# A change to a kernel

A Trainium2 kernel in raw Bass. Each change is traced through the code before it is run; then its result is given, and at the end why.

## The inputs

From the reference program:

~~~python
D_MODEL = 1024
BATCH = 1
SEQ = 256
DEPTH = 2
CHUNK = 64
Q_BLOCK = 128
ROPE_THETA = 500000.0
HEAD_DIM = 64
MLA_HEADS = 8
DIFF_HEADS = 4
FOX_HEADS = 4
D_MIX = (MLA_HEADS + DIFF_HEADS + FOX_HEADS) * HEAD_DIM
MLA_Q_RANK = 384
MLA_KV_RANK = 256
MLA_NOPE = 64
MLA_ROPE = 32
MLA_V = HEAD_DIM
DIFF_QK = HEAD_DIM // 2
DIFF_V = HEAD_DIM
DIFF_ROT = DIFF_QK // 4
DIFF_W = DIFF_HEADS * HEAD_DIM
FOX_W = FOX_HEADS * HEAD_DIM
IN_SPLITS = (MLA_Q_RANK, MLA_KV_RANK, MLA_ROPE,
             DIFF_W, DIFF_W, DIFF_W,
             FOX_W, FOX_W, FOX_W, FOX_HEADS)
IN_COLS = MLA_Q_RANK + MLA_KV_RANK + MLA_ROPE + 3 * DIFF_W + 3 * FOX_W + FOX_HEADS
N_EXPERTS = 16
N_GROUPS = 4
GROUP_SIZE = N_EXPERTS // N_GROUPS
TOP_K = 2
D_EXPERT = 512
DEEPNORM_ALPHA = (2 * DEPTH) ** 0.25
DEEPNORM_BETA = (8 * DEPTH) ** -0.25
LN_EPS = 1e-5
RMS_EPS = 1e-6
NEG_INF = -1e30
F32 = jnp.float32
D_FF = 2816
FFN_RESIDUAL = 0.5
SSD_HEADS = 16
SSD_HEAD_DIM = 64
SSD_GROUPS = 2
WINDOW = 128
def setup_inputs(seed=0):
    out = dict(first_inputs(seed))
    for name, value in second_inputs(seed + 1).items():
        if name != "x":
            out[name + "_2"] = value
    return out
def setup_inputs(seed=0):
    import zlib
    import numpy as np
    out = dict(_drawn_inputs(seed))
    spreads = {}
    factors = {'mla_q_norm_g': 8.0,
     'mla_kv_norm_g': 3.213,
     'diff_lam_k1': 3.323,
     'diff_subln_g': 2.715,
     'mem_norm_2': 7.332,
     'mem_knorm_2': 8.0,
     'ssd_conv_b_2': 3.858,
     'attn_bqkv_2': 4.569,
     'attn_qnorm_2': 7.84,
     'attn_knorm_2': 8.0,
     'attn_sinks_2': 18.825,
     'attn_bo_2': 4.142,
     'xattn_norm_2': 8.0,
     'xattn_qnorm_2': 8.0}
    for name, (base, spread) in spreads.items():
        noise = np.random.default_rng([zlib.crc32(name.encode()), seed]).standard_normal(out[name].shape)
        drawn = base * np.exp(spread * noise) if base else spread * noise
        out[name] = jnp.asarray(drawn.astype(out[name].dtype))
    for name, factor in factors.items():
        out[name] = (out[name] * factor).astype(out[name].dtype)
    return out
~~~

## The kernel

This version passes the check below. Parts that the changes do not touch are left out, as marked.

~~~python
from collections import Counter, namedtuple
from dataclasses import dataclass
from contextlib import ExitStack
import math
import numpy as np
import concourse.bass as bass
from concourse import mybir
F32 = mybir.dt.float32
F32R = mybir.dt.float32r
I32 = mybir.dt.int32
ACT = mybir.ActivationFunctionType
ALU = mybir.AluOpType
AXX = mybir.AxisListType.X
D, T, DEPTH, HD = 1024, 256, 2, 64
F, NE, FE = 2816, 16, 512
CW = 2048
NS, NR = 3, 3
# ... lines 18 to 46 left out
    hi = (np.asarray(x, np.float32).view(np.uint32) & 0xFFFFF000).view(np.float32)
# ... lines 48 to 108 left out
    return sum(c for _, c in ROWS[stage])
def plan_moving(K, N, wide=512):
    out = []
    for n0 in range(0, N, wide):
# ... lines 113 to 116 left out
            out.append((n0, w, k0, min(per, kt - k0)))
    return out
def pack_moving(W, wide=512):
# ... lines 120 to 125 stand in the diff
    return np.stack([g, u], axis=1).reshape(-1)
def pack_down(W, f):
    return W[f * 128:(f + 2) * 128].reshape(2, 128, -1).transpose(1, 0, 2).reshape(-1)
# ... lines 129 to 142 left out
def pack_experts(G, U, W):
    nf = FE // 128
    return [pack_quad(G[f // nf], U[f // nf], f % nf - f % 2, f % 2) if kind == "gu" else pack_down(W[f // nf], f % nf)
            for kind, f in plan_experts()]
def sizes_moving(K, N, wide=512):
    return [w * n for _, w, _, n in plan_moving(K, N, wide)]
WZ = 352
STREAM = []
# ... lines 151 to 157 stand in the diff
           ("ssd_xbc", [CW] * 6), ("ssd_z", sizes_moving(D, D + 16, WZ)), ("pool_in", sizes_moving(D, D)),
           ("pool_w", [CW]), ("out_pool", sizes_moving(D, D)), ("out_ssd", sizes_moving(D, D)),
           ("xwq0", sizes_moving(D, D)), ("xwo0", sizes_moving(D, D)), ("ffn20", [CW] * len(plan_gated(F // 128))),
           ("ffn11", [CW] * len(plan_gated(F // 128))), ("wkv", sizes_moving(D, 512)), ("wq1", sizes_moving(D, 512)), ("wq2", sizes_moving(D, 512)),
           ("wo_1", sizes_moving(512, D)), ("wo_2", sizes_moving(512, D)),
           ("xwq1", sizes_moving(D, D)), ("xwo1", sizes_moving(D, D)), ("ffn21", [CW] * len(plan_gated(F // 128)))]
def pack_weights(i):
    out = {}
    for l in range(DEPTH):
# ... lines 167 to 170 left out
        for n in ("dq", "dk"):
            cols[n] = cols[n].reshape(D, 4, 2, 32).transpose(0, 2, 1, 3).reshape(D, 256)
        for n in ("fq", "fk"):
            cols[n] = cols[n].reshape(D, 2, 2, 64).transpose(0, 2, 1, 3).reshape(D, 256)
        w_in = np.concatenate([cols[n] for n in IN_ORDER], axis=1)
# ... lines 176 to 182 stand in the diff
            wi = i[n + "_wi_2"][l]
            out[f"{n}{l}"] = pack_gated(wi[:, :F], wi[:, F:], i[n + "_wo_2"][l])
        out[f"xwq{l}"] = pack_moving(i["xattn_wq_2"][l])
        out[f"xwo{l}"] = pack_moving(i["xattn_wo_2"][l])
    out["mem_wkv"] = pack_moving(i["mem_wkv_2"])
# ... lines 188 to 191 left out
    even, odd = x[:, 0::2].reshape(D, 768), x[:, 1::2].reshape(D, 768)
# ... lines 193 to 239 left out
Mark = namedtuple("Mark", "sem value")
# ... lines 241 to 246 left out
class Clerk:
# ... lines 248 to 254 left out
    def tick(self, *keys, sem=None, by=1):
        sem = sem or self.name
        self.n[sem] += by
        for key in keys:
            self.K.at[key] = Mark(sem, self.n[sem])
        return self.K.sem[sem], by
# ... lines 261 to 263 left out
    def need(self, *keys):
        out = []
        for key in keys:
            if key is None or self.dry:
                continue
            if isinstance(key, list):
                out += self.need(*key)
                continue
            sem, value = key if isinstance(key, Mark) else self.K.at[key]
            if value > self.seen.get(sem, 0):
                self.seen[sem] = value
                out.append((self.K.sem[sem], value))
        return out
    def end(self, stage):
        self.K.at["end", stage, self.name] = self.last
    def chunk(self, name):
        i = self.chunks
        assert self.K.chunks[i][0] == name, (self.K.chunks[i], name)
        self.chunks += 1
        return i
# ... lines 284 to 289 left out
        after = Counter(c.n)
# ... lines 291 to 331 left out
    for _ in steps:
# ... lines 333 to 355 left out
def bc(ap, axis, n):
    ap = ap.unsqueeze(axis)
    shape = list(ap.shape)
    shape[axis] = n
    return ap.broadcast_to(shape)
def r3(ap, b):
    return ap.rearrange("p (a b) -> p a b", b=b)
def even_odd(ap, w):
    return ap.rearrange("p (s b d) -> p b s d", b=2, d=w)
PAIRS = [(0, 1), (2, 3)]
# ... lines 366 to 373 left out
class Kernel:
    def __init__(self, nc, ctx, d):
        self.nc, self.d = nc, d
        def sb(name, n, dt=F32):
            return ctx.enter_context(nc.sbuf_tensor(name, [128, n], dt))
        self.stage = [sb(f"stage{i}", CW // 2) for i in range(2 * NS)]
        self.hi = [sb(f"hi{i}", CW, F32R) for i in range(NR)]
        self.lo = [sb(f"lo{i}", CW, F32R) for i in range(NR)]
        self.thi = sb("thi", 8 * T, F32R)
        self.tlo = sb("tlo", 8 * T, F32R)
# ... lines 384 to 397 left out
        self.bank = [ctx.enter_context(nc.psum_tensor(f"bank{i}", [128, 512], F32)) for i in range(8)]
        names = ("pe", "act", "dve", "pool", "hi", "lo", "used", *(f"ld{i}" for i in range(2 * NS)),
                 "d_const", "d_mask", "d_x", "d_x1", "d_rw", "d_row", "d_ln", "d_late", "d_out")
        self.sem = {n: ctx.enter_context(nc.semaphore("s_" + n)) for n in names}
        self.at = {}
        self.ident = self.c("ident")
# ... lines 404 to 431 left out
    def room(self, at, n, count=None):
        if count is None:
            return self.scr[:, at:at + n]
        return [self.scr[:, at + i * n:at + (i + 1) * n] for i in range(count)]
# ... lines 436 to 446 left out
    def split_act(self, a, c):
        i = c.splits
        c.splits += 1
        if i >= len(self.chunks):
            return
        n = self.chunks[i][2]
        for p, (x, y) in enumerate(((0, n // 2), (n // 2, n))):
            for w in c.need(("ld", i, p), ("used", i - NR) if i >= NR else None):
                a.wait_ge(*w)
            a.activation(self.hi[i % NR][:, x:y], self.stage[(2 * i + p) % (2 * NS)][:, :y - x], ACT.Copy).then_inc(
                *c.tick(("hi", i, p), sem="hi"))
    def split_dve(self, v, c):
        i = c.splits
        c.splits += 1
        if i >= len(self.chunks):
            return
        n = self.chunks[i][2]
        for p, (x, y) in enumerate(((0, n // 2), (n // 2, n))):
            for w in c.need(("ld", i, p), ("hi", i, p), ("used", i - NR) if i >= NR else None):
                v.wait_ge(*w)
            v.tensor_tensor(self.lo[i % NR][:, x:y], self.stage[(2 * i + p) % (2 * NS)][:, :y - x],
                            self.hi[i % NR][:, x:y].bitcast(F32), ALU.subtract).then_inc(
                *c.tick(("lo", i, p), sem="lo"))
    def pieces(self, c, name, Kd, N, wide=512):
        kt = Kd // 128
        turn = 0
        for n0, w, k0, n in plan_moving(Kd, N, wide):
            c.chunk(name)
            yield turn, n0, w, k0 + n == kt
            turn += k0 + n == kt
    def moving_pe(self, t, c, S, name, Kd, N, ready, free, src=None, turned=False, pairs=PAIRS, wide=512, quarters=None):
        thi, tlo = src or (self.thi, self.tlo)
        np_ = len(pairs)
        kt = Kd // 128
        turn = 0
        for n0, w, k0, n in plan_moving(Kd, N, wide):
# ... lines 483 to 485 left out
            full = k0 + n == kt
# ... lines 487 to 492 left out
            def part(js, tts):
                for j in js:
                    for tt in tts:
                        xs = slice((k0 + j) * T + tt * 128, (k0 + j) * T + tt * 128 + 128)
                        ws = slice(j * w, (j + 1) * w)
# ... lines 498 to 511 left out
                m.then_inc(*c.tick(("used", i), *([(S, name, "mm", turn, 1)] if full else []), sem="used"))
            elif early:
# ... lines 514 to 517 left out
                m.then_inc(*c.tick(("used", i), *([(S, name, "mm", turn, tt) for tt in range(2)] if full else []),
                                   sem="used"))
            elif full:
                part(range(n), [0]).then_inc(*c.tick((S, name, "mm", turn, 0)))
                part(range(n), [1]).then_inc(*c.tick(("used", i), (S, name, "mm", turn, 1), sem="used"))
            else:
                part(range(n), range(2)).then_inc(*c.tick(("used", i), sem="used"))
            yield
            turn += full
    def pair_pe(self, t, c, S, name, f, bank, ready, free, turned=False):
        i = c.chunk(name)
        hi, lo = self.hi[i % NR], self.lo[i % NR]
        for x in c.need(("hi", i, 1), ("lo", i, 1), free, None if turned else ready):
            t.wait_ge(*x)
        def part(s, ks):
            out = self.bank[bank][:, s * T:(s + 1) * T]
            for k in ks:
                ws = slice((s * 8 + k) * 128, (s * 8 + k + 1) * 128)
# ... lines 536 to 547 left out
        part(1, range(8)).then_inc(*c.tick(("used", i), (S, "prod", f), sem="used"))
    def quad_pe(self, t, c, S, name, f, ready, free):
        i = c.chunk(name)
        hi, lo = self.hi[i % NR], self.lo[i % NR]
        for x in c.need(("hi", i, 1), ("lo", i, 1), free if f % 2 == 0 else None, ready):
            t.wait_ge(*x)
        for j in range(2):
            for s in range(2):
                out = self.bank[4 + (f - f % 2 + j) % 4][:, s * T:(s + 1) * T]
                for kk in range(4):
                    k = 4 * (f % 2) + kk
                    ws = slice(kk * 512 + (2 * s + j) * 128, kk * 512 + (2 * s + j + 1) * 128)
# ... lines 560 to 563 left out
        m.then_inc(*c.tick(("used", i), *([(S, "prod", f - 1), (S, "prod", f)] if f % 2 else []), sem="used"))
    def turn_pe(self, t, c, S, tag, src, kts, ready, free, b0=4, strip=None):
        strip = strip or (lambda tt, k: src(tt)[:, k * 128:(k + 1) * 128])
        for n, k0 in enumerate(range(0, kts, 2)):
            kk = min(2, kts - k0)
            bank = self.bank[b0 + n % 4]
            for w in c.need(ready, free[n]):
                t.wait_ge(*w)
            for j in range(kk):
                for tt in range(2):
                    m = t.transpose(bank[:, j * T + tt * 128:j * T + tt * 128 + 128],
                                    strip(tt, k0 + j), self.ident)
            m.then_inc(*c.tick((S, tag, "tp", n)))
    def turn_act(self, a, c, S, tag, kts, scale=None, free=None, hi=None, b0=4):
        hi = self.thi if hi is None else hi
# ... lines 579 to 590 left out
    def turn_dve(self, v, c, S, tag, kts, scale=None, free=None, hi=None, lo=None, b0=4):
        hi = self.thi if hi is None else hi
        lo = self.tlo if lo is None else lo
# ... lines 594 to 609 left out
    def turned(S, tag, kts=8):
        return [(S, tag, "lo", n) for n in range((kts + 1) // 2)]
# ... lines 612 to 626 left out
        for tt in range(2):
# ... lines 628 to 632 left out
        for tt in range(2):
# ... lines 634 to 646 left out
        for tt in range(2):
# ... lines 648 to 671 left out
        for tt in range(2):
            self.rms_act(a, c, S, ("n", tt), src[tt], 1, D, ready[tt], 64 + 8 * tt, junk)
    def rms_x_dve(self, v, c, S, src, out):
        for tt in range(2):
# ... lines 676 to 681 left out
        for tt in range(2):
# ... lines 683 to 690 left out
    def heads_pe(self, t, c, S, tag, src, n, width, ready, banks, free):
        for m, part in enumerate(self.blocks(n)):
            bank = self.bank[banks[m % len(banks)]]
            for w in c.need(ready, (S, tag, "ev", m - len(banks)) if m >= len(banks) else free[m]):
                t.wait_ge(*w)
            for j, (i, tt) in enumerate(part):
                ins = t.transpose(bank[0:width, j * 128:(j + 1) * 128], src(tt, i), self.ident)
            ins.then_inc(*c.tick((S, tag, "tp", m)))
    def heads_act(self, a, c, S, tag, n, width, dst, banks, p0=0, free=None):
        for m, part in enumerate(self.blocks(n)):
            if m % 2 == 0:
                for w in c.need((S, tag, "tp", m), free):
                    a.wait_ge(*w)
                i0 = part[0][0] * T
                a.activation(dst[p0:p0 + width, i0:i0 + len(part) * 128],
                             self.bank[banks[m % len(banks)]][0:width, :len(part) * 128], ACT.Copy).then_inc(
                    *c.tick((S, tag, "ev", m)))
    def heads_dve(self, v, c, S, tag, n, width, dst, banks, p0=0, free=None):
        for m, part in enumerate(self.blocks(n)):
            if m % 2:
                for w in c.need((S, tag, "tp", m), free):
                    v.wait_ge(*w)
                i0 = part[0][0] * T
                v.tensor_copy(dst[p0:p0 + width, i0:i0 + len(part) * 128],
                              self.bank[banks[m % len(banks)]][0:width, :len(part) * 128]).then_inc(
                    *c.tick((S, tag, "ev", m)))
    def heads(self, S, tag, n):
        return [(S, tag, "ev", m) for m in range(len(self.blocks(n)))]
# ... lines 719 to 726 left out
    def strips_act(self, a, c, S, tag, dst, bank, free=None):
# ... lines 728 to 730 left out
    def strips_dve(self, v, c, S, tag, dst, bank, free=None):
        for w in c.need((S, tag, "tp"), free):
            v.wait_ge(*w)
        v.tensor_copy(dst[:, 0:2 * T], self.bank[bank][:, :]).then_inc(*c.tick((S, tag, "ev")))
# ... lines 735 to 744 left out
    def attention_pe(self, t, c, S, units, ready, free, sc, pt, lean=False, order=None):
# ... lines 746 to 789 left out
    def attention_dve(self, v, c, S, units, pt, st2=None, lean=False, order=None):
# ... lines 791 to 858 left out
    def attention_act(self, a, c, S, units, sc, pt, order=None):
        for u, p in order or self.parts(len(units)):
# ... lines 861 to 874 left out
            elif p == 3:
                for w in c.need((S, "pT", u, 0), (S, "o", u - 2) if u > 1 else None):
                    a.wait_ge(*w)
                a.activation(pt[u % 2][:, 0:512], self.bank[4][:, :], ACT.Copy).then_inc(*c.tick((S, "pt", u, 0)))
            yield
    def gated_pe(self, t, c, S, name, plan, ready, turned, free4, free0, aside=None, quad=False):
        nf = max(f for k, f in plan if k == "gu") + 1
        for kind, f in plan:
# ... lines 883 to 900 left out
            for tt in range(2):
                for j, half in [(j, h) for h in range(2) for j in range(2)] if last else [(j, h) for j in range(2) for h in range(2)]:
                    at = ((f + j) % 4) * T + tt * 128
                    xs = slice(at, at + 128)
                    ws = slice(j * D + half * 512, j * D + half * 512 + 512)
# ... lines 906 to 911 left out
            m.then_inc(*c.tick(("used", i), (S, "down", f), (S, "sum", 1, 1), sem="used"))
# ... lines 913 to 917 left out
    def gated_act(self, a, c, S, name, plan, at, gate=False, aside=None, quad=False, factor=None):
        sil, val = self.room(at, T, 4), self.room(at + 4 * T, T, 4)
        for kind, f in plan:
# ... lines 921 to 924 left out
            for f in self.strips_then(f, quad, factor):
# ... lines 926 to 933 left out
                a.activation(self.ahi[:, sl], val[f % 4], ACT.Copy).then_inc(*c.tick((S, "ahi", f)))
            if aside:
                aside(f)
    def gated_pool(self, g, c, S, plan, at, gate, aside=None):
# ... lines 938 to 945 left out
    def gated_dve(self, v, c, S, name, plan, at, gate=False, aside=None, quad=False, factor=None):
# ... lines 947 to 975 left out
    def add_dve(self, v, c, S, name, pair_turn, bias=None, split=True):
        turn, n0, w, full = pair_turn
# ... lines 978 to 981 left out
        for tt in range(2):
# ... lines 983 to 992 left out
        for _ in self.pieces(c, name, D, D):
# ... lines 994 to 998 left out
        for tt in range(2):
# ... lines 1000 to 1017 left out
        for tt in range(2):
# ... lines 1019 to 1026 left out
    def turn_rows_pe(self, t, c, S, tag, src, ready, free):
        for tt in range(2):
            for n in range(4):
# ... lines 1030 to 1034 left out
                m.then_inc(*c.tick((S, tag, "tp", n)))
    def raw_turn_pe(self, t, c, S, before, free):
        for n in range(4):
# ... lines 1038 to 1043 left out
            m.then_inc(*c.tick((S, "n", "tp", n)))
# ... lines 1045 to 1049 left out
        for tt in range(2):
            self.half_means_dve(v, c, S, tt)
    def begin_act(self, a, c):
        for _ in range(NR - 1):
# ... lines 1054 to 1056 left out
        xs = self.mixer_rooms()["y"]
        for tt in range(2):
# ... lines 1059 to 1069 left out
    def before_mixer(self, l):
        return ("in", "lnin", self.mixer_rooms()["y"]) if l == 0 else (f"moe{l - 1}", "ln2_0", self.moe_rooms(l - 1)["y"])
    def mixer_rooms(self):
# ... lines 1073 to 1079 stand in the diff
        R["rt"] = [R["att"][1][:, 0:512], R["att"][1][:, 512:1024]]
        R["rt_late"] = [self.gb_[:, 1664:1920], self.room(at + 10240, 256)]
        R["lb"] = [proj[tt][:, 0:512] for tt in range(2)]
        R["o_mla"] = self.room(q_at, 512, 2)
        R["o_diff"] = [self.gb_[:, 1152 + 256 * tt:1408 + 256 * tt] for tt in range(2)]
# ... lines 1085 to 1087 left out
    def col(proj, tt, n):
        return proj[tt][:, IN_AT[n]:IN_AT[n] + IN_PARTS[n]]
    def mixer_units(self, l, S):
        R = self.mixer_rooms()
        qT, kT, fqT, fkT, lb = (R[n] for n in ("qT", "kT", "fqT", "fkT", "lb"))
        col = lambda tt, i: self.col(R["proj"], tt, i)
        cum = [self.st[:, 8:12], self.st[:, 12:16]]
        def unit(tt, heads, out, m, kT_, qT_, place, **kw):
            nk = 128 * (tt + 1)
            two = 2 if "lam" in kw else 1
            h0, ng = heads[0] // two, len(heads) // two
# ... lines 1099 to 1130 left out
        def vals(src, h0, two=1):
            return lambda j, k: src(k)[:, (h0 + j // two) * 64:(h0 + j // two + 1) * 64]
        units = []
        for tt, hs in ((0, range(8)), (1, range(4)), (1, range(4, 8))):
            units.append(unit(tt, list(hs), R["o_diff"], 128, kT, qT,
                              lambda h: (32 * (h // 2), 32 * (h // 2) + 32, h % 2 * T), scale=32 ** -0.5, lam=self.lam[:, 2:3],
                              ready=[(S, "dq", "ev"), (S, "dk", "ev")],
                              v=vals(lambda k: col(k, "dv"), hs[0] // 2, 2)))
        for tt in (0, 1):
            units.append(unit(tt, list(range(4)), R["o_fox"], 384, fkT, fqT,
                              lambda h: (64 * (h // 2), 64 * (h // 2) + 64, h % 2 * T), per=2, scale=0.125, shift=cum[tt],
                              ready=[(S, "fq", "ev"), (S, "fk", "ev"), (S, "cum"), (S, "lb")],
# ... lines 1143 to 1149 stand in the diff
            (2, 0), None, (2, 1), (3, 0), None, (2, 2), (3, 1), None,
            (2, 3), None, (3, 2), (2, 4), None, (3, 3), (4, 0), None, (4, 1), None, None, (3, 4), (4, 2), (4, 3), None,
            (4, 4), None, (5, 0), (5, 1), (6, 0), (5, 2), (6, 1), (5, 3), None, (6, 2), (5, 4), (7, 0), None, None, (7, 1),
            (6, 3), None, (7, 2), (6, 4), None, (7, 3), None, None, (7, 4), None, None]
    ORDER, BESIDE = placed(PLAN)
    def diff_squares_act(self, a, c, S, o):
        for tt in range(2):
            self.rms_act(a, c, S, ("dn", tt), o[tt], 4, 64, (S, "o", 2), 80 + 8 * tt, self.gb_[:, 1088:1152])
    def diff_means_dve(self, v, c, S):
        for tt in range(2):
            self.rms_dve(v, c, S, ("dn", tt), 4, 64, 1e-6, 80 + 8 * tt)
    def diff_pow(self, g, c, S):
        for tt in range(2):
            self.rms_pool(g, c, S, ("dn", tt), 4, 80 + 8 * tt)
    def diff_scaled_dve(self, v, c, l, S, o):
        lam_init = 0.8 - 0.6 * math.exp(-0.3 * l)
        for tt in range(2):
            x, col = r3(o[tt], 64), 80 + 8 * tt
            for w in c.need((S, ("dn", tt), "r")):
                v.wait_ge(*w)
            v.tensor_tensor(x, x, bc(self.st[:, col + 4:col + 8], 2, 64), ALU.mult).then_inc(*c.tick())
            for w in c.need(c.last):
# ... lines 1172 to 1181 stand in the diff
        for w in c.need("const" if l == 0 else joined(before)):
            t.wait_ge(*w)
        self.ln_turn_pe(t, c, S, "x", before, src, [None] * 4)
        x = self.turned(S, "x")
        for i, _ in enumerate(self.moving_pe(t, c, S, wi_a, D, 1024, x, [(None, None)] * 2, turned=True)):
# ... lines 1187 to 1189 left out
        two = [(6, 7)]
        def side():
# ... lines 1192 to 1204 left out
            self.turn_pe(t, c, S, "q", lambda tt: col(tt, "cq"), 3, (S, "lat", 0), [(S, "cum"), (S, "lb")], b0=6)
            yield
# ... lines 1207 to 1225 stand in the diff
            yield from self.moving_pe(t, c, S, wo_b, 512, D, ob, [ob], (self.thi[:, 4 * T:], self.tlo[:, 4 * T:]), pairs=two, quarters=0)
        mixed(self.attention_pe(t, c, S, self.mixer_units(l, S), None, [ev(wi_a, 0), ev(wi_a, 1),
# ... lines 1228 to 1237 left out
        for tt in range(2):
# ... lines 1239 to 1245 left out
        for tt in range(2):
            self.logits_pe(t, c, l, tt, 1)
        run(wo)
        c.end(S)
# ... lines 1250 to 1256 stand in the diff
        xT = R["att"][0], R["att"][1]
        for n in range(4):
            for w in c.need((S, "x", "tp", n)):
# ... lines 1260 to 1265 left out
            a.activation(self.thi[:, n * 512:(n + 1) * 512], xT[n // 2][:, n % 2 * 512:n % 2 * 512 + 512], ACT.Copy).then_inc(
                *c.tick((S, "x", "hi", n)))
        if l == 0:
            for w in c.need("masks"):
                a.wait_ge(*w)
            a.activation(self.maskr[:, :], self.room(2 * D, 640), ACT.Copy).then_inc(*c.tick())
        def proj_in(name, n_cols, c0):
            for turn, n0, w, full in self.pieces(c, name, D, n_cols):
                self.split_act(a, c)
                if full:
                    for x in c.need((S, name, "mm", turn, 0)):
                        a.wait_ge(*x)
                    a.activation(proj[0][:, c0 + n0:c0 + n0 + w], self.bank[(6 if c0 else PAIRS[turn][0])][:, :w],
                                 ACT.Copy).then_inc(*c.tick((S, name, "ev", turn, 0)))
# ... lines 1280 to 1284 left out
        for i, _ in enumerate(proj_in(wi_a, 1024, 0)):
# ... lines 1286 to 1299 left out
        def side():
# ... lines 1301 to 1321 left out
            for turn, n0, w, full in self.pieces(c, uq, 384, 768):
                self.split_act(a, c)
                for tt in range(2):
                    for x in c.need((S, uq, "mm", turn, tt)):
                        a.wait_ge(*x)
# ... lines 1327 to 1349 stand in the diff
            for _ in self.pieces(c, wo_b, 512, D):
                self.split_act(a, c)
# ... lines 1352 to 1357 left out
        for _ in self.pieces(c, wo_a, 512, D):
# ... lines 1359 to 1365 left out
    def rope(self, v, c, rt, x, H, half, cos, sin, after, *done):
        n = H * 2 * half
        t1, t2 = rt[0][:, :n], rt[1][:, :n]
        v4 = lambda y: y.rearrange("p (h s f) -> p h s f", s=2, f=half)
        co, si = (bc(bc(y, 1, 2), 1, H) for y in (cos, sin))
        x4 = x.rearrange("p h (s f) -> p h s f", s=2)
        for w in c.need(after, c.last):
            v.wait_ge(*w)
        v.tensor_tensor(v4(t1), x4, co, ALU.mult).then_inc(*c.tick())
        v.tensor_tensor(v4(t2), x4, si, ALU.mult).then_inc(*c.tick())
        for w in c.need(c.last):
            v.wait_ge(*w)
        v.tensor_tensor(x4[:, :, 0, :], v4(t1)[:, :, 0, :], v4(t2)[:, :, 1, :], ALU.subtract).then_inc(*c.tick())
        v.tensor_tensor(x4[:, :, 1, :], v4(t1)[:, :, 1, :], v4(t2)[:, :, 0, :], ALU.add).then_inc(*c.tick(*done))
# ... lines 1380 to 1386 left out
        for tt in range(2):
# ... lines 1388 to 1415 left out
            v.wait_ge(*w)
        v.tensor_scalar(ang, ang, pi, -pi, ALU.min, ALU.max).then_inc(*c.tick((S, "angle2")))
# ... lines 1418 to 1424 stand in the diff
        lam_init = 0.8 - 0.6 * math.exp(-0.3 * l)
        for w in c.need("const" if l == 0 else None):
# ... lines 1427 to 1438 left out
        rot = [(self.cos[:, tt * 20:tt * 20 + 16], self.sin[:, tt * 20:tt * 20 + 16],
                self.cos[:, tt * 20 + 16:tt * 20 + 20], self.sin[:, tt * 20 + 16:tt * 20 + 20]) for tt in range(2)]
        def proj_in(name, n_cols, c0):
            for turn, n0, w, full in self.pieces(c, name, D, n_cols):
                self.split_dve(v, c)
                if full:
                    for x in c.need((S, name, "mm", turn, 1)):
                        v.wait_ge(*x)
                    v.tensor_copy(proj[1][:, c0 + n0:c0 + n0 + w], self.bank[(7 if c0 else PAIRS[turn][1])][:, :w]).then_inc(
# ... lines 1448 to 1459 left out
        for i, _ in enumerate(proj_in(wi_a, 1024, 0)):
# ... lines 1461 to 1485 left out
        def side():
# ... lines 1487 to 1515 left out
            for b in range(2):
                v.scalar_tensor_tensor(r3(R["lb"][b], T)[0:4], bc(self.bank[7][0:4, 0:T], 1, 2), -8.0,
                                       bc(self.ident[0:4, 2 * b:2 * b + 2], 2, T), ALU.mult, ALU.mult).then_inc(
                    *c.tick((S, "lb")))
            self.turn_dve(v, c, S, "q", 3, hi=self.ahi, lo=self.alo, b0=6)
# ... lines 1521 to 1558 stand in the diff
            for turn, n0, w, full in self.pieces(c, wo_b, 512, D):
                self.split_dve(v, c)
                for _ in range(3):
                    yield
                for tt in range(2):
                    for x in c.need((S, wo_b, "mm", turn, tt)):
                        v.wait_ge(*x)
                    v.scalar_tensor_tensor(y[tt][:, n0:n0 + w], self.x(tt)[:, n0:n0 + w], ALPHA, self.bank[6 + tt][:, :w],
                                           ALU.mult, ALU.add).then_inc(*c.tick((S, wo_b, "ev", turn, tt)))
# ... lines 1568 to 1573 left out
        for turn, n0, w, full in self.pieces(c, wo_a, 512, D):
# ... lines 1575 to 1593 left out
        S = f"mix{l}"
        R = self.mixer_rooms()
# ... lines 1596 to 1613 left out
    def router_gains_dve(self, v, c, l):
        S, R = f"moe{l}", self.moe_rooms(l)
        wr = r3(self.rw, 16)
        for i, gb in enumerate("gb"):
# ... lines 1618 to 1620 left out
            v.tensor_tensor(R["wgb"][:, :, i, :], wr, bc(self.vecs[:, at:at + 8], 2, 16), ALU.mult).then_inc(*c.tick((S, "wgb")))
    def router_sums_pe(self, t, c, l):
        S, R = f"moe{l}", self.moe_rooms(l)
# ... lines 1624 to 1629 left out
        S, R = f"moe{l}", self.moe_rooms(l)
# ... lines 1631 to 1635 left out
    def router_turn_pe(self, t, c, l, half, tt):
        S, M = f"moe{l}", f"mix{l}"
        y = self.mixer_rooms()["y"]
        for n in (2 * half, 2 * half + 1):
# ... lines 1640 to 1644 left out
            if tt:
                m.then_inc(*c.tick((S, "yT", "tp", n), (S, "yT", "read", 1)))
            elif n == 3:
                m.then_inc(*c.tick((S, "yT", "read", 0)))
    def router_copy(self, e, c, l, n):
        S, R = f"moe{l}", self.moe_rooms(l)
# ... lines 1651 to 1653 left out
        if c.name == "act":
            e.activation(dst, src, ACT.Copy).then_inc(*c.tick((S, "yT", n)))
# ... lines 1656 to 1658 left out
        S, R, M = f"moe{l}", self.moe_rooms(l), f"mix{l}"
# ... lines 1660 to 1668 left out
        R = {"es": self.room(0, 2048), "xT": self.room(2048, 8 * T), "mm": self.room(4096, D, 2)}
# ... lines 1670 to 1690 left out
    def moe_pe(self, t, c, l):
        S, R = f"moe{l}", self.moe_rooms(l)
# ... lines 1693 to 1701 left out
        if l == DEPTH - 1:
            self.turn_pe(t, c, S, "mm", lambda tt: R["mm"][tt], 8, joined(S), [None] * 4)
            for _ in self.moving_pe(t, c, S, "mem_wkv", D, 2 * D, self.turned(S, "mm"), [(joined(S), joined(S))] * 2,
                                    turned=True):
                pass
        c.end(S)
    def moe_act(self, a, c, l):
        S, R = f"moe{l}", self.moe_rooms(l)
# ... lines 1710 to 1713 left out
        for tt in range(2):
            for w in c.need((f"mix{l}", "x", tt)):
                a.wait_ge(*w)
            a.activation(R["xhi"][tt], self.x(tt), ACT.Copy).then_inc(*c.tick((S, "xhi", tt)))
        arms(a, c, self.flag[0:1, 0:1], (S, "flag"), lambda: self.compact_act(a, c, l), lambda: self.dense_act(a, c, l), S)
        if l == DEPTH - 1:
# ... lines 1720 to 1722 left out
            for turn, n0, w, full in self.pieces(c, "mem_wkv", D, 2 * D):
# ... lines 1724 to 1726 left out
                for tt in range(2):
                    if n0 == D and tt == 0:
                        self.rms_x_act(a, c, "ffn10", [self.x(0), self.x(1)], self.xs(S), self.memk[:, 0:D])
                    if n0 < D:
                        for x in c.need((S, "mem_wkv", "mm", turn, tt)):
                            a.wait_ge(*x)
                        a.activation(R["mk"][tt][:, n0:n0 + w], self.bank[PAIRS[turn % 2][tt]][:, :w], ACT.Copy).then_inc(
# ... lines 1734 to 1738 left out
        S, R = f"moe{l}", self.moe_rooms(l)
# ... lines 1740 to 1747 left out
    def first_max(self, v, c, mx, out, x, order, n):
# ... lines 1749 to 1753 left out
        v.tensor_tensor(r3(out, n), r3(x, n), bc(mx, 2, n), ALU.is_equal).then_inc(*c.tick())
        for w in c.need(c.last):
            v.wait_ge(*w)
        v.tensor_tensor(r3(out, n), r3(out, n), bc(order, 1, 2), ALU.mult).then_inc(*c.tick())
# ... lines 1758 to 1762 left out
        v.tensor_tensor(r3(out, n), r3(out, n), bc(mx, 2, n), ALU.is_equal).then_inc(*c.tick())
    def moe_dve(self, v, c, l):
        S, R = f"moe{l}", self.moe_rooms(l)
# ... lines 1766 to 1781 left out
        for tt in range(2):
# ... lines 1783 to 1789 left out
        v.tensor_tensor(r3(bi, 16), r3(sc, 16), bc(self.row("moe", "rb"), 1, 2), ALU.add).then_inc(*c.tick())
        for w in c.need(c.last):
            v.wait_ge(*w)
        b4, pairs = r3(bi, 4), R["pairs"]
# ... lines 1794 to 1805 left out
        for tt in range(2):
# ... lines 1807 to 1845 left out
        for tt in range(2):
# ... lines 1847 to 1852 left out
        for turn, n0, w, full in self.pieces(c, "mem_wkv", D, 2 * D):
# ... lines 1854 to 1866 left out
        S, R = f"moe{l}", self.moe_rooms(l)
# ... lines 1868 to 1878 left out
        S, R = f"moe{l}", self.moe_rooms(l)
# ... lines 1880 to 1909 left out
        S, R = f"moe{l}", self.moe_rooms(l)
# ... lines 1911 to 1913 left out
        for tt in range(2):
# ... lines 1915 to 1928 left out
        S, R = f"moe{l}", self.moe_rooms(l)
# ... lines 1930 to 1933 left out
        S, R = f"moe{l}", self.moe_rooms(l)
# ... lines 1935 to 1947 left out
        for tt in range(2):
# ... lines 1949 to 1958 left out
        S, R = f"moe{l}", self.moe_rooms(l)
# ... lines 1960 to 1964 left out
    def compact_pe(self, t, c, l):
        S, R = f"moe{l}", self.moe_rooms(l)
# ... lines 1967 to 1983 left out
        for tt in range(2):
# ... lines 1985 to 1992 left out
        for kind, f in plan_experts():
# ... lines 1994 to 1996 left out
            if kind == "d":
# ... lines 1998 to 2005 left out
                for j in range(2):
                    xs = slice((p % 4) * T + j * C, (p % 4) * T + (j + 1) * C)
                    for half in range(2):
                        ws = slice(j * D + half * 512, j * D + half * 512 + 512)
# ... lines 2010 to 2013 left out
                m.then_inc(*c.tick(("used", i), (V, "down", p), sem="used"))
# ... lines 2015 to 2019 left out
            for kk in range(4):
# ... lines 2021 to 2023 left out
                xs, ws = slice(k * 512 + g * C, k * 512 + (g + 1) * C), slice(kk * 512, (kk + 1) * 512)
# ... lines 2025 to 2027 left out
            m.then_inc(*c.tick(("used", i), *([(V, "prod", p)] if f % 2 else []), sem="used"))
# ... lines 2029 to 2054 left out
        S, R = f"moe{l}", self.moe_rooms(l)
# ... lines 2056 to 2092 left out
        S, R = f"moe{l}", self.moe_rooms(l)
# ... lines 2094 to 2161 left out
        for tt in range(2):
# ... lines 2163 to 2180 left out
        gain, before = self.FFN[S]
        free = self.freed(before)
# ... lines 2183 to 2209 left out
        gain, before = self.FFN[S]
# ... lines 2211 to 2228 left out
        gain, before = self.FFN[S]
# ... lines 2230 to 2251 left out
        for tt in range(2):
# ... lines 2253 to 2282 left out
        S, before, wq, wo = f"cross{l}", ("ssd", "swa")[l], f"xwq{l}", f"xwo{l}"
        q, qT, P, pt = self.cross_rooms()
        free = self.freed(before)
        self.raw_turn_pe(t, c, S, before, free[4:])
        n_lo = self.turned(S, "n")
        def heads(n):
            self.heads_pe(t, c, S, ("h", n), lambda tt, i: q[tt][:, (4 * n + i) * 128:(4 * n + i + 1) * 128], 4, 128,
                          [(S, wq, "ev", n, tt) for tt in range(2)], (4 + 2 * n, 5 + 2 * n), n_lo[2 * n:2 * n + 2])
        for i, _ in enumerate(self.moving_pe(t, c, S, wq, D, D, n_lo, [free[0:2], free[2:4]], turned=True)):
# ... lines 2292 to 2294 left out
        for tt in range(2):
# ... lines 2296 to 2304 left out
        for tt in range(2):
# ... lines 2306 to 2312 left out
        for tt in range(2):
# ... lines 2314 to 2335 left out
        def heads(n):
            for w in c.need((S, ("h", n), "tp", 0)):
                a.wait_ge(*w)
            for i in range(2):
                a.activation(qT[:, (4 * n + i) * T:(4 * n + i + 1) * T], self.bank[4 + 2 * n][:, i * T:(i + 1) * T], ACT.Copy,
                             scale=self.vec(f"xqn{l}", i)).then_inc(*c.tick((S, ("h", n), "ev", 0)))
# ... lines 2342 to 2379 left out
        def heads(n):
            for w in c.need((S, ("h", n), "tp", 1)):
                v.wait_ge(*w)
            for i in range(2):
                v.tensor_scalar(qT[:, (4 * n + 2 + i) * T:(4 * n + 3 + i) * T], self.bank[5 + 2 * n][:, i * T:(i + 1) * T],
                                self.vec(f"xqn{l}", i), None, ALU.mult).then_inc(*c.tick((S, ("h", n), "ev", 1)))
# ... lines 2386 to 3227 left out
def program(nc, d, out):
    with ExitStack() as ctx:
        K = Kernel(nc, ctx, d)
# ... lines 3231 to 3264 left out
~~~

## The check

Each version is built for the chip and then run in the instruction-level simulator with its race detector on. The run must end, and the outputs must be finite and agree with the reference within bounds. A version can fail by a data race, a semaphore race, a deadlock, NaN or inf, wrong values, a read of memory that it has not written, or a refusal by the build. The simulator fills memory that was never written with NaN and refuses most reads of bytes that still belong to an earlier tile. The race detector takes semaphore waits and drains, with what follows from them, as order. Queue order serves between TensorE's matmuls and transposes, except in the row-tile case below; on another engine it does not order a compute instruction's write after an earlier compute instruction's read, whatever the distance. It also counts as data races, when nothing orders them, two engines on one PSUM bank and 32-partition quadrant, reads included; two matmuls from different row tiles of one tiling mode into one bank and quadrant; and two Pool instructions in which different Q7 cores both read or both write the same 16 partitions, the cores being counted from each operand's start partition. A wait on an engine's compute instruction covers its earlier compute instructions. Most reads of SBUF or PSUM bytes last written under another tensor's name are refused, padding included.

## Change 1, to the kernel above

~~~diff
--- before.py
+++ after.py
@@ -120,6 +120,8 @@
     K, N = W.shape
     return [W[k0 * 128:(k0 + n) * 128, n0:n0 + w].reshape(n, 128, w).transpose(1, 0, 2).reshape(-1)
             for n0, w, k0, n in plan_moving(K, N, wide)]
+def pack_still(W):
+    return W.reshape(2, 128, 4, 128).transpose(1, 2, 0, 3).reshape(-1)
 def pack_pair(G, U, f):
     g = G[:, f * 128:(f + 1) * 128].reshape(-1, 128, 128).transpose(1, 0, 2)
     u = U[:, f * 128:(f + 1) * 128].reshape(-1, 128, 128).transpose(1, 0, 2)
@@ -151,7 +153,7 @@
 for _l in range(DEPTH):
     STREAM += [(f"wi_a{_l}", sizes_moving(D, 1024)), (f"wi_b{_l}", sizes_moving(D, 1024)),
                (f"wi_c{_l}", sizes_moving(D, IN_COLS - 2048)), (f"uq{_l}", sizes_moving(384, 768)),
-               (f"ukv{_l}", sizes_moving(256, 1024)), (f"wo_b{_l}", sizes_moving(512, D)),
+               (f"ukv{_l}", [1024] + sizes_moving(256, 512)), (f"wo_b{_l}", sizes_moving(512, D)),
                (f"wo_a{_l}", sizes_moving(512, D)),
                (f"exp{_l}", [CW] * len(plan_experts()))]
 STREAM += [("mem_wkv", sizes_moving(D, 2 * D)), ("ffn10", [CW] * len(plan_gated(F // 128))),
@@ -176,7 +178,8 @@
         out[f"wi_a{l}"], out[f"wi_b{l}"] = pack_moving(w_in[:, :1024]), pack_moving(w_in[:, 1024:2048])
         out[f"wi_c{l}"] = pack_moving(w_in[:, 2048:])
         out[f"uq{l}"] = pack_moving(i["mla_w_uq"][l])
-        out[f"ukv{l}"] = pack_moving(i["mla_w_ukv"][l])
+        kv = i["mla_w_ukv"][l].reshape(256, 8, 2, 64)
+        out[f"ukv{l}"] = [pack_still(kv[:, :, 0].reshape(256, 512)), *pack_moving(kv[:, :, 1].reshape(256, 512))]
         out[f"wo_a{l}"], out[f"wo_b{l}"] = pack_moving(i["w_out"][l][:512]), pack_moving(i["w_out"][l][512:])
         out[f"exp{l}"] = pack_experts(i["exp_w_gate"][l], i["exp_w_up"][l], i["exp_w_down"][l])
         for n in ("ffn1", "ffn2"):
@@ -1073,7 +1076,7 @@
         q_at = 2 * IN_COLS
         at = q_at + 4096
         proj = self.room(0, IN_COLS, 2)
-        R = {"proj": proj, "q": self.room(q_at, 768, 2), "kf": self.room(q_at + 1536, 768, 2),
+        R = {"proj": proj, "q": self.room(q_at, 768, 2),
              "v": self.room(q_at + 3072, 512, 2), "att": self.room(at, 1024, 4),
              "qT": self.room(at + 4096, 8 * T), "kT": self.room(at + 6144, 8 * T),
              "fqT": self.room(at + 8192, 2 * T), "fkT": self.room(at + 9216, 2 * T), "y": self.room(at + 8192, D, 2)}
@@ -1143,7 +1146,7 @@
                               v=vals(lambda k: col(k, "fv"), 0)))
         for tt, hs in ((0, range(8)), (1, range(4)), (1, range(4, 8))):
             units.append(unit(tt, list(hs), R["o_mla"], 128, kT, qT, lambda h: (0, 96, h * T), scale=96 ** -0.5,
-                              ready=[self.heads(S, "hq", 8), self.heads(S, "hk", 8)],
+                              ready=[self.heads(S, "hq", 8), *[(S, "hk", "ev", n) for n in range(6)]],
                               v=vals(lambda k: R["v"][k], hs[0])))
         return units
     PLAN = [(0, 0), None, (0, 1), (1, 0), None, (0, 2), (1, 1), None, (0, 3), (1, 2), None, (0, 4), (1, 3), None, (1, 4), None,
@@ -1172,10 +1175,26 @@
                 v.wait_ge(*w)
             v.scalar_tensor_tensor(x, x, 1.0 - lam_init, bc(self.row("mla", "subln"), 1, 4),
                                    ALU.mult, ALU.mult).then_inc(*c.tick((S, "dn", tt)))
+    def keys_pe(self, t, c, S, name, ready, free):
+        i = c.chunk(name)
+        hi, lo = self.hi[i % NR], self.lo[i % NR]
+        for w in c.need(("hi", i, 1), ("lo", i, 1), ready, free):
+            t.wait_ge(*w)
+        for b in range(2):
+            for s in (2 * b, 2 * b + 1):
+                out = self.bank[6 + b][:, s % 2 * T:(s % 2 + 1) * T]
+                for k in range(2):
+                    ws, xs = slice((2 * s + k) * 128, (2 * s + k + 1) * 128), slice(k * T, (k + 1) * T)
+                    t.matmul(out, hi[:, ws], self.thi[:, xs], start=(k == 0), stop=False)
+                    t.matmul(out, hi[:, ws], self.tlo[:, xs], start=False, stop=False)
+                    m = t.matmul(out, lo[:, ws], self.thi[:, xs], start=False, stop=(k == 1))
+            m.then_inc(*c.tick((S, "hk", "mm", b), *([("used", i)] if b else []), sem="used" if b else None))
+    def keys_out(self, kT, b, odd):
+        return r3(kT, T)[0:64, 4 * b + odd:4 * b + odd + 3:2, :], r3(self.bank[6 + b][64 * odd:64 * odd + 64, :], T)
     def mixer_pe(self, t, c, l):
         S, (before, ln, src) = f"mix{l}", self.before_mixer(l)
         R = self.mixer_rooms()
-        proj, q, kf = R["proj"], R["q"], R["kf"]
+        proj, q = R["proj"], R["q"]
         col = lambda tt, i: self.col(proj, tt, i)
         wi_a, wi_b, wi_c, uq, ukv, wo_b, wo_a = (f"{n}{l}" for n in ("wi_a", "wi_b", "wi_c", "uq", "ukv", "wo_b", "wo_a"))
         ev = lambda name, turn: [(S, name, "ev", turn, tt) for tt in range(2)]
@@ -1207,19 +1226,22 @@
             yield from self.moving_pe(t, c, S, uq, 384, 768, self.turned(S, "q", 3), [self.turned(S, "q", 3)],
                                       (self.ahi, self.alo), pairs=two)
             self.turn_pe(t, c, S, "kv", lambda tt: col(tt, "ckv"), 2, (S, "lat", 1), ev(uq, 1), b0=6)
-            yield
-            for i, _ in enumerate(self.moving_pe(t, c, S, ukv, 256, 1024, self.turned(S, "kv", 2),
-                                                 [[self.turned(S, "kv", 2), (S, uq, "ev", 1, 1)]], pairs=two)):
-                yield
-                if i == 0:
-                    yield
-                    yield
-            self.heads_pe(t, c, S, "hq", lambda tt, h: q[tt][:, h * 96:(h + 1) * 96], 8, 96, (S, "qroped"), (6, 7), ev(ukv, 1))
-            yield
-            self.heads_pe(t, c, S, "hk", lambda tt, h: kf[tt][:, h * 96:(h + 1) * 96], 8, 96,
-                          ev(ukv, 0) + ev(ukv, 1), (6, 7), self.heads(S, "hq", 8)[2:])
-            yield
-            self.turn_pe(t, c, S, "ob", None, 4, [(S, "dn", 0), (S, "dn", 1), (S, "o", 4)], self.heads(S, "hk", 8)[2:], b0=6,
+            for w in c.need((S, "kroped")):
+                t.wait_ge(*w)
+            for tt in range(2):
+                m = t.transpose(self.bank[7][0:32, tt * 128:(tt + 1) * 128], col(tt, "kr"), self.ident)
+            m.then_inc(*c.tick((S, "kr", "tp")))
+            yield
+            kv, keys = self.turned(S, "kv", 2), [(S, "hk", "ev", n) for n in range(6)]
+            self.keys_pe(t, c, S, ukv, kv, keys[0:2])
+            yield
+            yield
+            yield
+            yield from self.moving_pe(t, c, S, ukv, 256, 512, kv, [[keys[2:4], keys[4:6]]], pairs=two)
+            self.heads_pe(t, c, S, "hq", lambda tt, h: q[tt][:, h * 96:(h + 1) * 96], 8, 96, (S, "qroped"), (6, 7), ev(ukv, 0))
+            yield
+            yield
+            self.turn_pe(t, c, S, "ob", None, 4, [(S, "dn", 0), (S, "dn", 1), (S, "o", 4)], self.heads(S, "hq", 8)[2:], b0=6,
                          strip=lambda tt, k: R["o_diff" if k < 2 else "o_fox"][tt][:, k % 2 * 128:k % 2 * 128 + 128])
             yield
             ob = self.turned(S, "ob", 4)
@@ -1250,7 +1272,7 @@
     def mixer_act(self, a, c, l):
         S, (before, ln, src) = f"mix{l}", self.before_mixer(l)
         R = self.mixer_rooms()
-        proj, q, kf, qT, kT = (R[n] for n in ("proj", "q", "kf", "qT", "kT"))
+        proj, q, qT, kT = (R[n] for n in ("proj", "q", "qT", "kT"))
         wi_a, wi_b, wi_c, uq, ukv, wo_b, wo_a = (f"{n}{l}" for n in ("wi_a", "wi_b", "wi_c", "uq", "ukv", "wo_b", "wo_a"))
         for w in c.need("const" if l == 0 else joined(before)):
             a.wait_ge(*w)
@@ -1327,23 +1349,28 @@
                     a.activation(q[tt][:, n0:n0 + w], self.bank[6 + tt][:, :w], ACT.Copy).then_inc(*c.tick((S, uq, "ev", turn, tt)))
                 yield
             self.turn_act(a, c, S, "kv", 2, b0=6)
-            yield
-            for turn, n0, w, full in self.pieces(c, ukv, 256, 1024):
-                self.split_act(a, c)
-                for tt in range(2):
-                    h0 = n0 // 128
-                    for x in c.need((S, ukv, "mm", turn, tt), (S, "kroped")):
-                        a.wait_ge(*x)
-                    a.activation(r3(kf[tt], 96)[:, h0:h0 + 4, 0:64], r3(self.bank[6 + tt][:, :w], 128)[:, :, 0:64],
-                                 ACT.Copy).then_inc(*c.tick((S, ukv, "k", turn, tt)))
-                yield
-                if turn == 0:
-                    self.diff_squares_act(a, c, S, R["o_diff"])
-                    yield
-                    yield
+            for w in c.need((S, "kr", "tp")):
+                a.wait_ge(*w)
+            a.activation(r3(kT, T)[64:96, 0:4, :], bc(self.bank[7][0:32, 0:T], 1, 4), ACT.Copy).then_inc(*c.tick((S, "hk", "ev", 0)))
+            yield
+            c.chunk(ukv)
+            self.split_act(a, c)
+            for b in range(2):
+                for w in c.need((S, "hk", "mm", b)):
+                    a.wait_ge(*w)
+                a.activation(*self.keys_out(kT, b, 0), ACT.Copy).then_inc(*c.tick((S, "hk", "ev", 2 + 2 * b)))
+            yield
+            self.diff_squares_act(a, c, S, R["o_diff"])
+            yield
+            yield
+            c.chunk(ukv)
+            self.split_act(a, c)
+            for w in c.need((S, ukv, "mm", 0, 0)):
+                a.wait_ge(*w)
+            a.activation(R["v"][0], self.bank[6][:, :], ACT.Copy).then_inc(*c.tick((S, ukv, "ev", 0, 0)))
+            yield
             self.heads_act(a, c, S, "hq", 8, 96, qT, (6, 7))
             yield
-            self.heads_act(a, c, S, "hk", 8, 96, kT, (6, 7))
             yield
             self.turn_act(a, c, S, "ob", 4, hi=self.thi[:, 4 * T:], b0=6)
             yield
@@ -1418,7 +1445,7 @@
     def mixer_dve(self, v, c, l):
         S, (before, ln, src) = f"mix{l}", self.before_mixer(l)
         R = self.mixer_rooms()
-        proj, q, kf, vv, qT, kT, y = (R[n] for n in ("proj", "q", "kf", "v", "qT", "kT", "y"))
+        proj, q, vv, qT, kT, y = (R[n] for n in ("proj", "q", "v", "qT", "kT", "y"))
         col = lambda tt, i: self.col(proj, tt, i)
         row = lambda n: self.row("mla", n)
         wi_a, wi_b, wi_c, uq, ukv, wo_b, wo_a = (f"{n}{l}" for n in ("wi_a", "wi_b", "wi_c", "uq", "ukv", "wo_b", "wo_a"))
@@ -1521,38 +1548,39 @@
             scaled(1, "ckv", "kvg", 72)
             for tt in range(2):
                 cm, sm, _, _ = rot[tt]
-                self.rope(v, c, R["rt_late"], col(tt, "kr").unsqueeze(1), 1, 16, cm, sm, None)
-                for x in c.need(c.last):
-                    v.wait_ge(*x)
-                v.tensor_copy(r3(kf[tt], 96)[:, :, 64:96], bc(col(tt, "kr"), 1, 8)).then_inc(*c.tick((S, "kroped")))
+                self.rope(v, c, R["rt_late"], col(tt, "kr").unsqueeze(1), 1, 16, cm, sm, None, (S, "kroped"))
             yield
             for _ in self.pieces(c, uq, 384, 768):
                 self.split_dve(v, c)
                 yield
             self.turn_dve(v, c, S, "kv", 2, b0=6)
-            yield
-            for turn, n0, w, full in self.pieces(c, ukv, 256, 1024):
-                self.split_dve(v, c)
-                if turn == 0:
-                    for tt in range(2):
-                        cm, sm, _, _ = rot[tt]
-                        self.rope(v, c, R["rt_late"], r3(q[tt], 96)[:, :, 64:96], 8, 16, cm, sm,
-                                  [(S, uq, "ev", n, tt) for n in range(2)], (S, "qroped"))
-                for tt in range(2):
-                    h0 = n0 // 128
-                    for x in c.need((S, ukv, "k", turn, tt)):
-                        v.wait_ge(*x)
-                    v.tensor_copy(r3(vv[tt], 64)[:, h0:h0 + 4, :], r3(self.bank[6 + tt][:, :w], 128)[:, :, 64:128]).then_inc(
-                        *c.tick((S, ukv, "ev", turn, tt)))
-                yield
-                if turn == 0:
-                    self.diff_means_dve(v, c, S)
-                    yield
-                    self.diff_scaled_dve(v, c, l, S, R["o_diff"])
-                    yield
+            for w in c.need((S, "kr", "tp")):
+                v.wait_ge(*w)
+            v.tensor_copy(r3(kT, T)[64:96, 4:8, :], bc(self.bank[7][0:32, 0:T], 1, 4)).then_inc(*c.tick((S, "hk", "ev", 1)))
+            yield
+            c.chunk(ukv)
+            self.split_dve(v, c)
+            for tt in range(2):
+                cm, sm, _, _ = rot[tt]
+                self.rope(v, c, R["rt_late"], r3(q[tt], 96)[:, :, 64:96], 8, 16, cm, sm,
+                          [(S, uq, "ev", n, tt) for n in range(2)], (S, "qroped"))
+            for b in range(2):
+                for w in c.need((S, "hk", "mm", b)):
+                    v.wait_ge(*w)
+                v.tensor_copy(*self.keys_out(kT, b, 1)).then_inc(*c.tick((S, "hk", "ev", 3 + 2 * b)))
+            yield
+            self.diff_means_dve(v, c, S)
+            yield
+            self.diff_scaled_dve(v, c, l, S, R["o_diff"])
+            yield
+            c.chunk(ukv)
+            self.split_dve(v, c)
+            for w in c.need((S, ukv, "mm", 0, 1)):
+                v.wait_ge(*w)
+            v.tensor_copy(vv[1], self.bank[7][:, :]).then_inc(*c.tick((S, ukv, "ev", 0, 1)))
+            yield
             self.heads_dve(v, c, S, "hq", 8, 96, qT, (6, 7))
             yield
-            self.heads_dve(v, c, S, "hk", 8, 96, kT, (6, 7))
             yield
             self.turn_dve(v, c, S, "ob", 4, hi=self.thi[:, 4 * T:], lo=self.tlo[:, 4 * T:], b0=6)
             yield
~~~

### Trace

1. Hunks in order.
 - `pack_still` is new. It gives 128 partitions by 8 blocks of 128 columns.
 - `STREAM`: `ukv` becomes `[1024] + sizes_moving(256, 512)`.
 - `pack_weights` splits `mla_w_ukv` into keys (packed still) and values (packed moving).
 - `mixer_rooms` drops `kf`.
 - The MLA units' `ready` takes keys `(S, "hk", "ev", 0..5)`.
 - `keys_pe` writes banks 6 and 7. `keys_out` pairs `kT` rows 0:64 with half a bank.
 - PE side: transposes of `kr` into bank 7 rows 0:32, then `keys_pe`, one value chunk, `hq`, `ob`.
 - ACT side: `kr` into `kT` rows 64:96 for heads 0:4, even keys, value tile 0.
 - DVE side: `kr` for heads 4:8, odd keys, value tile 1. `kroped` moves onto `rope`.

2. Packing. `W.reshape(2, 128, 4, 128).transpose(1, 2, 0, 3)` puts (s, k, m) at column (2s+k)*128+m, 1024 columns in all. `keys_pe` reads `ws` from (2*s+k)*128: s=0,k=0 is 0:128; s=1,k=1 is 384:512; s=3,k=1 is 896:1024. The value chunk has w=512 and n=2, so 1024 columns. The chunk count stays two and each size stays 1024. `kv[:, :, 0]` holds column h*64+d, so strip s carries heads 2s (output rows 0:64) and 2s+1 (rows 64:128). This agrees.

3. `keys_out`. For b=0, odd=0, heads are 0:3:2, which are 0 and 2, from bank 6 rows 0:64, columns 0:256 and 256:512. Strips s=0,1 sit there. For b=1, odd=1, heads are 5:8:2, which are 5 and 7, from bank 7 rows 64:128. Right.

4. Does `start=(k == 0)` of the second strip harm the first in the same bank? By the Trainium skill's PSUM page it clears written bits over the bank and leaves the data. Strip 2b has already issued its last product, and nothing adds to it afterwards. The sums stand.

5. `keys_pe` increments. For b=0 the tick is on `pe`; for b=1 it is on `used`, with both `("hk","mm",1)` and `("used", i)`. ACT and DVE wait on each b separately. The wait before writing is `keys[0:2]`, the two `kr` evacuations. The value matmuls wait for keys 2 to 5, which are all evacuations of banks 6 and 7. Every key name has a writer: ACT ticks 0, 2, 4 and DVE ticks 1, 3, 5.

6. Even and odd key copies run together on one bank. ACT reads rows 0:64 (quadrants 0 and 1), DVE reads rows 64:128 (quadrants 2 and 3). The quadrants are disjoint, so no conflict arises.

7. `kroped`. `rope` ticks it on its final `add`. The tt=1 pass overwrites the mark, and a wait on that later DVE instruction covers the earlier ones. PE waits for it before transposing `col(tt, "kr")`, so the source is ready.

8. Destination of the `kr` transposes, bank 7. Its last user is `uq` turn 1, whose tile 1 is read by ACT with `self.bank[6 + tt][:, :w]`, w=256, ticking `(S, uq, "ev", 1, 1)`. Is that waited for? `turn_pe` for "kv" has kts=2, so only n=0, and needs `free[0]`, which is `(S, uq, "ev", 1, 0)`: the bank 6 read. The new wait is `(S, "kroped")` alone, a DVE mark made before the `uq` pieces. The removed block carried `(S, uq, "ev", 1, 1)` in the moving matmuls' free list; the new `keys_pe` wait comes only after the transposes. ACT may still be reading bank 7, quadrant 0, columns 0:256, when PE writes rows 0:32 of those columns. An attention part between the `uq` chunk and this step could have waited on a later ACT mark, but those lines are left out. No printed line orders the pair.

9. Readers of the transposed `kr`. ACT: `for w in c.need((S, "kr", "tp"))`, then an activation from `bc(self.bank[7][0:32, 0:T], 1, 4)`, ticking `("hk","ev",0)`. DVE: the same wait, then a `tensor_copy` from `bc(self.bank[7][0:32, 0:T], 1, 4)`, ticking `("hk","ev",1)`. Both engines read bank 7, quadrant 0. Does anything put one before the other? DVE's preceding `turn_dve` can depend on the ACT "hi" mark of "kv", but that activation is issued ahead of the `kr` activation, so it does not cover it. ACT's next steps are a yield and then the `("hk","mm",b)` waits, all after its read. DVE does not wait on `("hk","ev",0)` before its copy, and ACT does not wait on `("hk","ev",1)` before its activation. The pair is unordered. The Trainium skill's PSUM page says that VectorE and ScalarE on one bank and quadrant at once collide, reads against reads included, and can return wrong data. The check counts the same thing as a race.

10. Is the `kr` copy legal otherwise? 32 partitions start at 0 in PSUM and at 64 in SBUF, the zero-step dimension is on a source, and the dtype is fp32. `heads_act` likewise has an offset `p0`. The operands look acceptable.

11. `kT` reuse. Differential units read `kT` columns 0:512 through `strips`. The `kr` copies now write rows 64:96 earlier than `hk` did. They wait on a PE tick, which covers PE reads issued before it. Unit 2's scores `(2, 0)` come early in `PLAN`; the exact slot of this side step depends on omitted lines, but the `diff_squares_act` wait on `(S, "o", 2)` two steps later puts it well past `(2, 0)`. No fault is shown here.

12. Value copies. ACT reads bank 6 after `mm` 0,0 and DVE reads bank 7 after `mm` 0,1, in separate banks. `hq` then waits for `ev(ukv, 0)`. `ob` uses `heads(S, "hq", 8)[2:]`, the last evacuations of banks 6 and 7. These hold.

13. Weighing. The surest fault is step 9: two engines read bank 7, rows 0:32, behind one shared wait with no edge between them, on every layer. Step 8 adds a write against an ACT read of the same quadrant, also unordered on the printed lines. Both are of the same class. Arithmetic, shapes and semaphore names hold, so the run should get as far as the detector and be stopped by a PSUM data race.

Verdict before the run: it fails with a data race (chance of passing: 4 in 100).

### Result

The version failed with a data race.

~~~text
PsumBankConflict: PSUM bank conflict (core 0): PE WRITE(bank7) and the earlier Activation READ(bank7) both use PSUM bank 7, partitions 0-31, and nothing orders them: the earlier instruction is Activation instruction #80 and engine PE is only synchronized with Activation instructions through #79.
Prior Instruction I-31885 : ACT Activation wait:S[s_used]>=11 out=[dt.float32@scr_set+5704:[[19240, 128], [1, 256]]] in=[dt.float32@bank7_set:[[512, 128], [1, 256]], 0, 1, 0] func=ActivationFunctionType.Copy  update:S[s_act]++1
Current Instruction I-3061 :  PE Matmult wait:S[s_dve]>=100 out=[dt.float32@bank7_set:[[512, 32], [1, 128]]] in=[dt.float32@const_sb_set:[[1200, 128], [1, 128]], dt.float32@scr_set+1540:[[19240, 128], [1, 32]]] start_tensor_calc=True stop_tensor_calc=True is_transpose=True tile_size=(128, 32) tile_position=(0, 0) 
~~~

## Trying a fix

Step 8: Activation #80 writes `scr` at 5704, which is `q[1]` from column 512, so it is the `(S, uq, "ev", 1, 1)` read of bank 7; PE knows only #79. The transposes need that mark. Step 9's paired reads also need an edge, DVE after ACT.

~~~diff
--- before.py
+++ after.py
@@ -1227,5 +1227,5 @@
                                       (self.ahi, self.alo), pairs=two)
             self.turn_pe(t, c, S, "kv", lambda tt: col(tt, "ckv"), 2, (S, "lat", 1), ev(uq, 1), b0=6)
-            for w in c.need((S, "kroped")):
+            for w in c.need((S, "kroped"), (S, uq, "ev", 1, 1)):
                 t.wait_ge(*w)
             for tt in range(2):
@@ -1555,5 +1555,5 @@
                 yield
             self.turn_dve(v, c, S, "kv", 2, b0=6)
-            for w in c.need((S, "kr", "tp")):
+            for w in c.need((S, "kr", "tp"), (S, "hk", "ev", 0)):
                 v.wait_ge(*w)
             v.tensor_copy(r3(kT, T)[64:96, 4:8, :], bc(self.bank[7][0:32, 0:T], 1, 4)).then_inc(*c.tick((S, "hk", "ev", 1)))
~~~

PE now waits for the last `uq` read of bank 7, and DVE reads the transposed `kr` only after ACT has. ACT's copy needs only `kr` "tp" and its own earlier work in the same side step, so no cycle appears. Later writes to bank 7 already wait for both copies. What remains is a hidden overlap in the early writes to `kT` rows 64:96, which rests on left-out lines; that seems unlikely. Chance of passing: 87 in 100.

The patched version passed the check.

The pass confirms that the two waits together suffice; neither was run alone, so the DVE one is not proven by a run, and the patched version was not run on a chip. The patch cures both orderings. It gives up the overlap of the two `kr` copies, which bank 7 does not allow. DVE could instead go first, with ACT waiting for `(S, "hk", "ev", 1)`; the `uq` mark could also join `free[0]` of the "kv" `turn_pe`.

## Why change 1 failed

The rule is in the check and the Trainium skill's PSUM page: two engines on one bank and quadrant at once collide, reads against reads included. Before the change, the free list of the `ukv` matmuls held the first write to bank 7 back until ACT's read of it.

A chip is exposed too. The transposes can also overwrite columns 0:256 before ACT has read them.

The trace in hindsight. Step 8 decided it: it names the reported pair, the missing mark and the removed wait that used to carry it.

Step 13 puts the weight on the other pair: "The surest fault is step 9", with step 8 as an addition. The result does not refute step 9, but the conflict reported was step 8's. It also settles the doubt left there about omitted lines: none of them gave PE the missing order.

Step 9's two unordered reads are not in the message, and that pair alone was not run. The patched version lacks that fault, since DVE there waits for `(S, "hk", "ev", 0)`.

Step 11's conclusion stands. The `diff_squares_act` wait orders nothing before it, but it bounds the placing: ACT would deadlock if it waited for `(S, "o", 2)` ahead of its own part `(2, 3)`. Two side steps before that, in `PLAN`, still lie past `(2, 0)`. The patched version keeps this placing.

To carry over. When new PE writes are put ahead of matmuls whose free list guarded a PSUM bank, check that the last reader of each bank and quadrant written is ordered before the new first write, tile by tile. Of its free list, a single-group `turn_pe` waits only for `free[0]`.
